# A change to a kernel

A Trainium2 kernel in raw Bass. Each change is traced through the code before it is run; then its result is given, and at the end why.

## The inputs

From the reference program:

~~~python
D_MODEL = 1024
BATCH = 1
SEQ = 256
DEPTH = 2
HEAD_DIM = 64
HGRN_WIDTH = D_MODEL // 4
HGRN_HEADS = HGRN_WIDTH // HEAD_DIM
HGRN_KEY_DIM = HEAD_DIM
HGRN_VAL_DIM = HEAD_DIM
HGRN_KEY_WIDTH = HGRN_HEADS * HGRN_KEY_DIM
HGRN_CHUNK = 64
ATTN_WIDTH = 3 * D_MODEL // 8
ATTN_HEADS = ATTN_WIDTH // HEAD_DIM
DILATED_PAIRS = ((128, 1), (512, 4), (2048, 16))
ATTN_BLOCK = 128
NUM_BUCKETS = 32
MAX_DISTANCE = 2048
SSM_WIDTH = D_MODEL - HGRN_WIDTH - ATTN_WIDTH
SSM_HEADS = SSM_WIDTH // HEAD_DIM
SSM_GROUPS = 2
SSM_STATE = 128
SSM_CONV = 4
SSM_CHUNK = 64
SSM_CONV_CH = SSM_WIDTH + 2 * SSM_GROUPS * SSM_STATE
MIX_WIDTH = HGRN_WIDTH + ATTN_WIDTH + SSM_WIDTH
IN_SIZES = (HGRN_KEY_WIDTH, HGRN_KEY_WIDTH, HGRN_WIDTH, HGRN_WIDTH, ATTN_WIDTH, ATTN_WIDTH, ATTN_WIDTH, SSM_WIDTH, SSM_CONV_CH, SSM_HEADS)
IN_COLS = 2 * HGRN_KEY_WIDTH + 2 * HGRN_WIDTH + 3 * ATTN_WIDTH + SSM_WIDTH + SSM_CONV_CH + SSM_HEADS
PEER_HEADS = 8
PEER_NKEYS = 128
PEER_DKEY = 128
def setup_inputs(seed=0):
    out = dict(first_inputs(seed))
    for name, value in second_inputs(seed + 1).items():
        if name != "x":
            out[name + "_2"] = value
    return out
def setup_inputs(seed=0):
    import zlib
    import numpy as np
    out = dict(_drawn_inputs(seed))
    spreads = {}
    factors = {'hgrn_norm_w': 6.446,
     'q_norm_w': 8.0,
     'k_norm_w': 8.0,
     'rel_bias': 3.554,
     'ssm_d': 5.503,
     'ssm_norm_w': 3.073,
     'ffn_norm_w': 8.0,
     'peer_w_query': 2.682,
     'peer_sub_keys': 2.692,
     'peer_down': 2.978,
     'peer_up': 2.681,
     'norm_mix_2': 4.598,
     'norm_ffn_2': 2.954,
     'norm_final_2': 8.21,
     'rg_conv_b_2': 3.059,
     'rg_b_a_2': 29.031,
     'rg_b_x_2': 22.028,
     'nsa_b_gate_2': 64.0,
     'nsa_pe_k_2': 64.0,
     'nsa_pe_v_2': 64.0}
    for name, (base, spread) in spreads.items():
        noise = np.random.default_rng([zlib.crc32(name.encode()), seed]).standard_normal(out[name].shape)
        drawn = base * np.exp(spread * noise) if base else spread * noise
        out[name] = jnp.asarray(drawn.astype(out[name].dtype))
    for name, factor in factors.items():
        out[name] = (out[name] * factor).astype(out[name].dtype)
    return out
~~~

## The kernel

This version passes the check below. Parts that the changes do not touch are left out, as marked.

~~~python
from contextlib import ExitStack
import numpy as np
import concourse.bass as bass
from concourse import mybir
F32 = mybir.dt.float32
U32 = mybir.dt.uint32
U8 = mybir.dt.uint8
ALU = mybir.AluOpType
ACT = mybir.ActivationFunctionType
AX = mybir.AxisListType
P = 128
T = 256
TT = T // P
D = 1024
KD = D // P
DEPTH = 2
# ... lines 17 to 27 left out
NKEYS = 128
HYBRID_BLOCKS = 11
NSA_BLOCKS = 9
RG_BLOCKS_N = 7
# ... lines 32 to 37 stand in the diff
MAX_DISTANCE = 2048
NH = 16
NG = 4
# ... lines 41 to 63 left out
CHOICE_AT = 57
KEY_BANKS = ((2, 3), (6, 7), (4, 5), (6, 7))
LATE_ROWS_AT = 48
# ... lines 67 to 73 stand in the diff
    s = slot_of(section, b)
    earlier = sum(slot_of(n, i) == s for n in range(section) for i in range(SECTION_BLOCKS[n]))
# ... lines 76 to 98 left out
class Chain:
    def __init__(self, eng, sem):
        self.eng, self.sem, self.n = eng, sem, 0
    def begin(self, sem):
        self.sem, self.n = sem, 0
    def add(self, ins):
        self.n += 1
        ins.then_inc(self.sem, 1)
    def sync(self):
        self.eng.wait_ge(self.sem, self.n)
# ... lines 109 to 111 left out
def program(nc, I, out):
    ctx = ExitStack()
    with ctx:
        def sb(n, s, d=F32):
            return ctx.enter_context(nc.sbuf_tensor(n, s, d))
        ring = sb("weight_ring", [P, SLOTS * SLOT])
        X = sb("residual", [P, TT, D])
        HT = sb("hidden_T", [P, KD, T])
# ... lines 120 to 139 left out
        bank = [ctx.enter_context(nc.psum_tensor(f"bank{i}", [P, 512], F32)) for i in range(8)]
# ... lines 141 to 194 left out
        XN = at4(TT, D)
# ... lines 196 to 239 left out
        ncol = at6(16)
# ... lines 241 to 247 left out
        mlp_more = at7(MLP_RING - 4, 2048)
        WSUM = at7(2, 4, 512)
        ASUM = at7(2, 4, P)
        act_c = at7(4, T)
        act_g = at7(2, T)
# ... lines 253 to 260 stand in the diff
        YST = stat[:, 184:196]
        front_names = (
            "norm_squares norm_mean norm_root norm_scaled norm_turned norm_hidden "
            "proj_done proj_out_act proj_out_dve out_added "
# ... lines 265 to 274 left out
        section_names = "hidden_ready stream_added dve_chain".split()
# ... lines 276 to 286 left out
        S = {n: ctx.enter_context(nc.semaphore(n)) for n in front_names + "nsa_copied nsa_gates nsa_loaded nsa_query nsa_aside nsa_part_added final_out".split()}
        section_own = [{} for _ in range(DEPTH + 2)]
        for early in range(DEPTH):
            for n, first in enumerate(section_names + step_names + peer_names):
                later = (section_names + mlp_names + late_names[early].split())[n:n + 1]
                sem = ctx.enter_context(nc.semaphore("_or_".join([f"{first}_in_{early}"] + [f"{name}_in_{DEPTH + early}" for name in later])))
                section_own[early][first] = sem
                for name in later:
                    section_own[DEPTH + early][name] = sem
# ... lines 296 to 312 left out
        block = ctx.enter_context(nc.Block())
        def enter(section):
            S.update(section_own[section])
        @block.sync
        def _(sp):
            def block(n, b, load):
                s = slot_of(n, b)
                sp.dma_start(ring[:, s * SLOT:(s + 1) * SLOT], load(b)).then_inc(block_loaded[s], 16)
            def dense(n, load, loaded=SLOTS):
                for b in range(loaded, SECTION_BLOCKS[n]):
                    if b >= SLOTS:
                        sp.wait_ge(S["proj_done"], 2 * (b - SLOTS + 1) + 2 * (b == HYBRID_BLOCKS - 1))
                    block(n, b, load)
            def clear(group):
                for name in group:
                    sp.sem_clear(S[name])
            def clear_section(section):
                for sem in section_own[section].values():
                    sp.sem_clear(sem)
            def mixer_loads():
                sp.dma_start(TOEP, bass.AP(tensor=toep_dram.tensor, offset=0, ap=[[1, P], [384, AH], [1, T]])).then_inc(
# ... lines 334 to 355 stand in the diff
                    r, earlier = buffer_of(l, i), earlier_in_buffer(l, i)
                    if not earlier:
                        sp.wait_ge(S["proj_done"], 2 * last_in_slot[r // 2] + 2)
                    elif earlier[-1] < PAIRS // 2:
                        sp.wait_ge(S["hidden_ready"], 2 * (earlier[-1] + 1))
                    else:
                        sp.wait_ge(S["step_used"], earlier[-1] + 1 - PAIRS // 2)
                    sp.dma_start(ring[:, r * 2048:(r + 1) * 2048], load(i)).then_inc(S[f"step_loaded{r}"], 16)
                    if i == PAIRS // 2 + 16:
                        sp.wait_ge(S["hidden_kept"], kept(NKEYS - 1))
                        sp.wait_ge(S["gated"], GROUPS)
# ... lines 367 to 371 left out
                sp.wait_ge(S["late_gated"], NKEYS - 1 - CUT[0])
                sp.wait_ge(S["pair_added"], TILES - GBUF)
                for b in range(SLOTS):
                    if b:
                        sp.wait_ge(S["step_used"], PAIRS // 2 - 4 + 2 * b)
# ... lines 377 to 380 left out
            sp.dma_start(X[:, 0, :], x[:, 0, :]).then_inc(rows_loaded[0], 16)
            sp.dma_start(X[:, 1, :], x[:, 1, :]).then_inc(rows_loaded[1], 16)
            sp.dma_start(ident[:], I["c_ident"]).then_inc(first_loaded, 16)
            block(0, 0, hybrid_block[0])
            for dst, name in ((lball, "lower_bounds_in"), (arena[:, 30300:31324].rearrange("p (l t) -> p l t", t=P), "c_masks"),
                              (causal, "c_causal"), (anti, "c_anti"), (iota, "c_iota")):
                sp.dma_start(dst[:], I[name]).then_inc(const_loaded, 16)
            sp.dma_start(arena[0:NUM_BUCKETS + 1, 31600:31600 + AH], I["rel_bias_aug"]).then_inc(const_loaded, 16)
            sp.dma_start(arena[0:NUM_BUCKETS + 1, 31700:31700 + 384], I["c_bucket"]).then_inc(const_loaded, 16)
            sp.wait_ge(block_loaded[0], 16)
            block(0, 1, hybrid_block[0])
            block(0, 2, hybrid_block[0])
            sp.wait_ge(bias_ready, 1)
            sp.dma_start(toep_dram, arena[0:AH, 32200:32200 + 384]).then_inc(bias_stored, 16)
            sp.wait_ge(bias_stored, 16)
# ... lines 396 to 400 left out
            sp.wait_ge(S["back_turned"], TT)
# ... lines 402 to 405 left out
            sp.wait_ge(S["back_turned"], TT)
            enter(2)
            for dst, name in ((ncol, "cols_nsa"), (nrow, "rows_nsa"), (ZC[:, :, 2, 0:32], "pe_nsa"), (W2, "w2_nsa"), (dcon, "c_distance"),
                              (valid, "c_valid")):
                src = I[name].partition_broadcast(P) if name == "rows_nsa" else I[name]
                sp.dma_start(dst, src).then_inc(S["nsa_loaded"], 16)
# ... lines 412 to 417 left out
            for tt in range(TT):
                sp.wait_ge(S["final_out"], tt + 1)
                sp.dma_start(y[:, tt, :], XN[:, tt, :]).then_inc(out_stored, 16)
            sp.wait_ge(out_stored, 16 * TT)
        @block.tensor
        def _(pe):
            mm = nc.tensor.matmul
# ... lines 425 to 440 stand in the diff
            def turn_rows(src, turned):
                for tt in range(TT):
                    for kq in range(2):
                        for k in range(4):
                            last = turn(bank[tt * 2 + kq][:, k * P:(k + 1) * P],
                                        src[:, tt, (kq * 4 + k) * P:(kq * 4 + k + 1) * P])
                        last.then_inc(turned, 1)
            def blk(b):
                s = slot_of(section[0], b)
                pe.wait_ge(block_loaded[s], 16 * loads_until(section[0], b))
                if b >= 2:
                    pe.wait_ge(S["proj_out_act"], b - 1)
                    pe.wait_ge(S["proj_out_dve"], b - 1)
                return ring[:, s * SLOT:(s + 1) * SLOT].rearrange("p (k n) -> p k n", k=KD)
            def rows(b, src, n=512, between={}):
                w = blk(b)
                for tt in range(TT):
                    for k in range(KD):
                        last = mm(bank[4 + 2 * (b % 2) + tt][:, 0:n], src[:, k, tt * P:(tt + 1) * P], w[:, k, 0:n],
# ... lines 460 to 462 left out
                    last.then_inc(S["proj_done"], 1)
            def out_rows(first):
                w = [blk(first), blk(first + 1)]
                for tt in range(TT):
                    for c in range(2):
# ... lines 468 to 470 left out
                        last.then_inc(S["proj_done"], 1)
            def out_halves(first, src, ready):
                w = [blk(first), blk(first + 1)]
                for k0 in (0, KD // 2):
                    pe.wait_ge(ready, k0 + KD // 2)
                    for tt in range(TT):
                        for c in range(2):
                            for k in range(k0, k0 + KD // 2):
                                last = mm(bank[4 + 2 * ((first + c) % 2) + tt][:], src[:, k, tt * P:(tt + 1) * P], w[c][:, k, :],
                                          start=k == 0, stop=k == KD - 1)
                            if k0:
                                last.then_inc(S["proj_done"], 1)
            def columns(b, tiles=4, small=0, between={}):
                w = blk(b)
                for j in range(tiles + bool(small)):
                    m = P if j < tiles else small
                    for k in range(KD):
                        last = mm(bank[4 + 2 * (b % 2) + j // 2][0:m, (j % 2) * T:(j % 2 + 1) * T],
                                  w[:, k, j * P:j * P + m], HT[:, k, :], start=k == 0, stop=k == KD - 1)
                        if k < KD - 1 and (j, k) in between:
# ... lines 491 to 531 stand in the diff
            for _ in range(16):
                mm(bank[5][:, 0:P], pick8[:], pick8[:], start=True, stop=True)
            pe.wait_ge(first_loaded, 16)
            def hybrid(l):
                subk = subks[:, l, :]
                norm(0, 5 if l else None)
                def level(lv):
                    pe.wait_ge(S["level_qk"], lv + 1)
                    if lv == 0:
                        pe.wait_ge(S["proj_out_act"], 1)
# ... lines 542 to 555 left out
                def hgrn_product():
                    pe.wait_ge(S["level_kept"], 9)
                    pe.wait_ge(S["proj_out_act"], 4)
# ... lines 559 to 698 left out
                w_out = [blk(7), blk(8)]
# ... lines 700 to 708 left out
                out_part(1, 0, early)
                pe.wait_ge(S["mix_T"], 5)
# ... lines 711 to 717 stand in the diff
                    if m == 0:
                        pe.wait_ge(params_loaded, 80)
# ... lines 720 to 722 left out
                    for h in range(4):
                        for c in range(2):
                            last = mm(bank[KEY_BANKS[m][c]][:, h * P:(h + 1) * P],
                                      QT[64 * c:64 * c + 64, h0 + h, tt * P:(tt + 1) * P], subk[64 * c:64 * c + 64, :],
# ... lines 727 to 733 stand in the diff
                def token_rows():
                    pe.wait_ge(S["scores_copied"], 8)
                    pe.wait_ge(S["rows_repeated"], 2)
                    for n in range(2):
                        for k in range(KD):
                            last = turn(bank[4 + 2 * n + k // 4][:, (k % 4) * P:(k % 4 + 1) * P], REPEATED[:, n, k, :])
                    last.then_inc(S["pair_rows"], 1)
                def hidden(s):
# ... lines 742 to 748 left out
                    for k in range(KD):
                        last = mm(bank[s % 3][:, 0:DT_TOK], w[:, k * P:(k + 1) * P], HT[:, k, 0:DT_TOK],
                                  start=k == 0, stop=k == KD - 1)
                    last.then_inc(S["hidden_ready"], 1)
# ... lines 753 to 816 left out
                pe.sem_inc(S["down_done"], 1)
# ... lines 818 to 830 left out
            norm(0, 5)
            columns(0, between=hidden_last(0))
            for b in (1, 2):
                columns(b)
            w = blk(3)
# ... lines 836 to 846 left out
                    last.then_inc(S["rg_gates"], 1)
            pe.wait_ge(S["rg_gates"], KD)
# ... lines 849 to 860 stand in the diff
                    for k in range(KD):
                        mm(bank[b - 1][:, tt * 256:(tt + 1) * 256], HT[:, k, tt * P:(tt + 1) * P], w[:, k, 256:512],
                           start=k == 0, stop=k == KD - 1)
                for n in range(2):
                    for k in range(KD):
                        last = mm(bank[4 + 2 * (b % 2) + n][:, 0:T], w[:, k, n * P:(n + 1) * P], HT[:, k, :],
                                  start=k == 0, stop=k == KD - 1)
                    last.then_inc(S["proj_done"], 1)
            rows(3, HT, 48)
            w1 = blk(4).rearrange("p k n -> p (k n)").rearrange("p (w r n) -> p w r n", w=2, r=32)
            pe.wait_ge(S["nsa_loaded"], 16 * 6)
# ... lines 872 to 879 left out
            def cmp_taken():
                pe.wait_ge(S["cmp_hidden"], 4)
                pe.sem_inc(S["proj_done"], 2)
# ... lines 883 to 890 left out
            def nsa_scores(n, br):
                if n or br:
                    pe.wait_ge(S["nsa_biased"], 4 * n + 2 * br)
                if br == 0:
                    if n < 2:
                        pe.wait_ge(S["proj_out_act"], 6)
# ... lines 897 to 934 left out
                    pe.sem_inc(S["proj_done"], 2)
# ... lines 936 to 996 left out
            for c in range(2):
                out_part(0, c, (KD - 1,), out_bank(0, c), False, True).then_inc(S["proj_done"], 1)
# ... lines 999 to 1005 stand in the diff
            for l in range(DEPTH):
                enter(l)
                pool.wait_ge(S["norm_hidden"], 8)
                for n, (t0, t1) in enumerate(((GT0, T), (GT1, GT0))):
                    tokens, times = t1 - t0, P // (t1 - t0)
                    nc.gpsimd.tensor_copy(REPEATED[:, n].rearrange("p k (r t) -> p k r t", t=tokens),
                                          HT[:, :, t0:t1].unsqueeze(2).broadcast_to([P, KD, times, tokens])).then_inc(
# ... lines 1013 to 1055 left out
                    gather(j)
            for section in range(DEPTH, DEPTH + 2):
                enter(section)
# ... lines 1059 to 1069 stand in the diff
            def norm(count, added=None):
                for tt in range(TT):
                    for c in range(2):
                        if added is None:
                            act.wait_ge(rows_loaded[tt], 16)
                        else:
                            act.wait_ge(added, 2 * tt + c + 1)
                        A(JUNK[:, tt, c * 512:(c + 1) * 512], X[:, tt, c * 512:(c + 1) * 512], ACT.Square,
                          accum_out=SST[:, 16 + 2 * tt + c:17 + 2 * tt + c]).then_inc(S["norm_squares"], 1)
                    act.wait_ge(S["norm_mean"], count * TT + tt + 1)
                    A(SST[:, 4 + tt:5 + tt], SST[:, 2 + tt:3 + tt], ACT.Sqrt).then_inc(S["norm_root"], 1)
# ... lines 1081 to 1088 stand in the diff
            act.dma_start(pcols[:], I["cols_h"].rearrange("l p c -> p l c")).then_inc(cols_loaded, 16)
            for l in range(DEPTH):
                act.dma_start(prows[:, l, :], I["rows_h"][l].partition_broadcast(P)).then_inc(params_loaded, 16)
# ... lines 1092 to 1096 left out
            def hybrid(l):
                pdt = pdts[:, l, :]
                norm(0, section_own[l - 1]["stream_added"] if l else None)
# ... lines 1100 to 1103 left out
                act.wait_ge(S["proj_done"], 2)
# ... lines 1105 to 1119 left out
                act.wait_ge(S["proj_out_act"], 4)
# ... lines 1121 to 1132 left out
                act.wait_ge(S["proj_out_act"], 7)
# ... lines 1134 to 1191 left out
                def pair(j):
# ... lines 1193 to 1196 left out
                    A(cpair[:, u:u + 1], cpair[:, u:u + 1], ACT.Copy, scale=picked[:, 1, j:j + 1]).then_inc(S["pair_weight"], 1)
                j = 0
                for s in range(HALF):
# ... lines 1200 to 1207 left out
                    if s == CHOICE_AT:
                        for w in range(3):
                            act.wait_ge(S["choice_turned"], w + 1)
                            A(IT[:, w, :], bank[3 + w][:, 0:DT_TOK], ACT.Copy).then_inc(S["choice_T"], 1)
# ... lines 1212 to 1230 left out
                while j < TILES:
                    if j == LATE_ROWS_PAIR:
                        act.wait_ge(S["pair_rows"], 6)
                        for q in range(2):
                            A(GX[0:TILES2, 0, q * 512:(q + 1) * 512], bank[2 + q][0:TILES2, :], ACT.Copy).then_inc(S["pair_rows"], 1)
                    if j == LATE_ROWS_PAIR + 14:
                        act.wait_ge(S["pair_rows"], 9)
                        for q in range(2):
                            A(GX[:, 0, q * 512:(q + 1) * 512], bank[2 + q][:], ACT.Copy).then_inc(S["pair_rows"], 1)
# ... lines 1240 to 1243 left out
                for q in range(2):
                    A(OT[:, 2 * q:2 * q + 2, :].rearrange("p a b -> p (a b)"), bank[4 + q][:, 0:2 * DT_TOK], ACT.Copy).then_inc(
                        S["down_copied"], 1)
            def stream_act():
                for i in range(STEPS_MLP):
                    act.wait_ge(S["hidden_ready"], i + 1)
                    if i >= 2:
                        act.wait_ge(S["hidden_gated"], i - 1)
                    A(act_g[:, i % 2, :], hidden_bank(i)[:, 0:T], ACT.Relu).then_inc(S["hidden_act"], 1)
                act.wait_ge(S["product_done"], 1)
                A(OUT1, bank[1][:], ACT.Copy).then_inc(S["hidden_act"], 1)
            for l in range(DEPTH):
                enter(l)
                hybrid(l)
            enter(DEPTH)
            norm(0, section_own[DEPTH - 1]["stream_added"])
            act.wait_ge(S["dt_bent"], 1)
            A(rt[:, 1, :], rt[:, 0, :], ACT.Exp).then_inc(S["dt_exp"], 1)
            act.sem_inc(S["proj_out_act"], 2)
            def gelu_half(b, tiles):
                for half in range(2):
                    act.wait_ge(S["proj_done"], 2 * b + 1 + half)
                    last = A(YG[:, tiles + 2 * half:tiles + 2 * half + 2, :].rearrange("p a b -> p (a b)"),
                             bank[4 + 2 * (b % 2) + half][:], ACT.Gelu_apprx_tanh)
                last.then_inc(S["proj_out_act"], 1)
            gelu_half(2, 0)
            act.wait_ge(S["rg_half"], 1)
            for c in range(KD):
                act.wait_ge(S["rg_gates"], c + 1)
                for g, dst in enumerate((RG_R, RG_I)):
                    A(dst[:, c, :], bank[c % 4][:, g * T:(g + 1) * T], ACT.Sigmoid,
# ... lines 1275 to 1277 left out
            act.sem_inc(S["proj_out_act"], 1)
# ... lines 1279 to 1288 left out
            for b in (1, 2):
                act.wait_ge(S["proj_done"], 2 * b + 1)
                A(VS[:, b - 1, :, :, 0:HD].rearrange("p t g d -> p (t g) d"), bank[b - 1][:].rearrange("p (n d) -> p n d", d=HD), ACT.Copy)
                A((KS[:, 0, :] if b == 1 else KW[:, 0, NC:NC + T]), bank[4 + 2 * (b % 2)][:, 0:T], ACT.Copy).then_inc(
# ... lines 1293 to 1296 left out
            act.sem_inc(S["proj_out_act"], 1)
# ... lines 1298 to 1304 left out
            act.sem_inc(S["proj_out_act"], 1)
# ... lines 1306 to 1320 left out
            def heads_T(k):
                act.wait_ge(S["mix_turned"], k + 1)
                A(OAT[:, k, :], bank[3][:, 0:T], ACT.Copy).then_inc(S["mix_T"], 1)
            nsa_probs(0)
            nsa_probs(1)
            for p in range(NH // 2):
# ... lines 1327 to 1333 left out
                if p < 4:
                    act.wait_ge(S["nsa_aside"], p + 1)
                    A(Q8[:, 4 + p, :], bank[2][:, 0:T], ACT.Copy, scale=HD ** -0.5).then_inc(S["nsa_query"], 1)
                if p == 3:
                    act.wait_ge(S["nsa_query"], 4)
                    act.sem_inc(S["proj_out_act"], 1)
# ... lines 1340 to 1345 left out
        def _(dve):
            V = nc.vector
            chain = Chain(dve, section_own[0]["dve_chain"])
            link, add, sync = chain.link, chain.add, chain.sync
            def bc(ap, shape):
                return ap.broadcast_to(shape)
            def norm_rows(count, tt, weights=None):
                half = SST[:, 16 + 2 * tt:18 + 2 * tt]
                dve.wait_ge(S["norm_squares"], 4 * count + 2 * tt + 1)
                link(V.tensor_scalar(SST[:, tt:tt + 1], half[:, 0:1], 1.0 / D, EPS, ALU.mult, ALU.add))
                dve.wait_ge(S["norm_squares"], 4 * count + 2 * tt + 2)
                V.scalar_tensor_tensor(SST[:, 2 + tt:3 + tt], half[:, 1:2], 1.0 / D, SST[:, tt:tt + 1], ALU.mult, ALU.add).then_inc(
                    S["norm_mean"], 1)
                dve.wait_ge(S["norm_root"], TT * count + tt + 1)
                link(V.reciprocal(SST[:, 6 + tt:7 + tt], SST[:, 4 + tt:5 + tt]))
                if weights is not None:
                    V.scalar_tensor_tensor(XN[:, tt, :], X[:, tt, :], SST[:, 6 + tt:7 + tt], weights, ALU.mult, ALU.mult).then_inc(
                        S["final_out"], 1)
                    return
                for kq in range(2):
                    V.tensor_scalar(XN[:, tt, kq * 512:(kq + 1) * 512], X[:, tt, kq * 512:(kq + 1) * 512], SST[:, 6 + tt:7 + tt], None,
                                    ALU.mult).then_inc(S["norm_scaled"], 1)
# ... lines 1368 to 1395 stand in the diff
            def log1p_exp(x, e, r, z, z2, p, done):
                link(V.tensor_scalar(r, e, 2.0, None, ALU.add))
# ... lines 1398 to 1405 left out
                link(V.scalar_tensor_tensor(done, x, 0.0, p, ALU.max, ALU.add))
            V.memset(stat[:, 253:254], 1.0).then_inc(one_ready, 1)
            V.memset(pick8[:], 0.0).then_inc(one_ready, 1)
            def hybrid(l):
# ... lines 1410 to 1412 left out
                norm(0, pcol[:, 0:8])
                if l == 0:
# ... lines 1415 to 1420 left out
                    V.tensor_tensor(lball[:], lball[:], bc(lo.unsqueeze(1), [P, DEPTH, 2]), ALU.subtract).then_inc(bounds_done, 1)
# ... lines 1422 to 1432 left out
                    V.tensor_copy(pick8[:].rearrange("p (a b) -> p a b", b=8), ident[:, 0:8].unsqueeze(1).broadcast_to([P, 16, 8])).then_inc(
                        bounds_done, 1)
                    dve.wait_ge(bounds_done, 10)
                    V.tensor_reduce(fold[:, 120:128], ident[:].rearrange("p (a b) -> p b a", b=8), AX.X, ALU.add).then_inc(bounds_done, 1)
# ... lines 1437 to 1448 left out
                dve.sem_inc(S["proj_out_dve"], 1)
# ... lines 1450 to 1701 left out
                def choose(n, tile):
# ... lines 1703 to 1754 left out
                    for c, (pf, key) in enumerate(((PAF, N1), (PBF, N2))):
# ... lines 1756 to 1758 left out
                        done = 3 * n + c + 1
# ... lines 1760 to 1788 left out
                dve.sem_inc(S["pack_ready"], 1)
# ... lines 1790 to 1793 left out
                dve.sem_inc(S["routing_done"], 1)
# ... lines 1795 to 1828 left out
                for tt in range(TT):
                    dve.wait_ge(S["back_turned"], tt + 1)
                    for q in range(2):
                        V.tensor_tensor(X[:, tt, q * 512:(q + 1) * 512], X[:, tt, q * 512:(q + 1) * 512], bank[2 * tt + q][:],
                                        ALU.add).then_inc(S["stream_added"], 1)
            def stream_dve():
                for p in range(MLP_PAIRS):
                    i, j = 2 * p, 2 * p + 1
                    b = [mlp_buffer(n)[:, D + c * 512:D + (c + 1) * 512] for n in (i, j) for c in range(2)]
                    a = [act_c[:, n % 4, tt * P:(tt + 1) * P] for tt in range(TT) for n in (i, j)]
                    asum, wsum = ASUM[:, p % 2], WSUM[:, p % 2]
# ... lines 1840 to 1846 stand in the diff
                    V.tensor_tensor(wsum[:, 1, :], b[3], wsum[:, 0, :], ALU.subtract).then_inc(S["combined"], 1)
                    dve.wait_ge(S["combined"], 8 * p + 3)
                    V.tensor_tensor(wsum[:, 3, :], b[2], wsum[:, 1, :], ALU.subtract).then_inc(S["combined"], 1)
                    for n in (i, j):
                        dve.wait_ge(S["hidden_act"], n + 1)
# ... lines 1852 to 1854 left out
                    V.tensor_tensor(asum[:, 0, :], a[2], a[3], ALU.add).then_inc(S["combined"], 1)
                    V.tensor_tensor(asum[:, 2, :], a[0], a[2], ALU.subtract).then_inc(S["combined"], 1)
                    dve.wait_ge(S["combined"], 8 * p + 5)
                    V.tensor_tensor(asum[:, 1, :], asum[:, 0, :], a[0], ALU.subtract).then_inc(S["combined"], 1)
                    dve.wait_ge(S["combined"], 8 * p + 7)
                    V.tensor_tensor(asum[:, 3, :], a[1], asum[:, 1, :], ALU.subtract).then_inc(S["combined"], 1)
                x = [X[:, tt, c * 512:(c + 1) * 512] for tt in range(TT) for c in range(2)]
                dve.wait_ge(S["hidden_act"], STEPS_MLP + 1)
                dve.wait_ge(S["product_done"], 2)
                V.tensor_tensor(OUT2[:, 0, :], bank[2][:], OUT1, ALU.add).then_inc(S["out_parts"], 1)
# ... lines 1865 to 1885 stand in the diff
                hybrid(l)
            enter(DEPTH)
            chain.begin(S["dve_chain"])
# ... lines 1889 to 1891 left out
            norm(0, rcol[:, 0:8])
            rw = rcol[:, 16:48].rearrange("p (c j) -> p c j", j=4)
            for n in range(4):
                b, half = n // 2, n % 2
                dve.wait_ge(S["proj_done"], n + 1)
# ... lines 1897 to 1907 left out
                dve.sem_inc(S["conv_done"], 1)
                if half:
                    dve.sem_inc(S["proj_out_dve"], 1)
# ... lines 1911 to 1914 left out
            dve.sem_inc(S["proj_out_dve"], 3)
# ... lines 1916 to 1926 left out
            def states(q):
# ... lines 1928 to 1932 left out
                dve.wait_ge(S["proj_out_act"], (3, 5)[q])
# ... lines 1934 to 1940 left out
            link(V.reciprocal(rec[1], rec[1]))
            decays(1)
# ... lines 1943 to 1955 stand in the diff
                V.tensor_copy((KS[:, 1, :] if b == 1 else KW[:, 1, NC:NC + T]), bank[5 + 2 * (b % 2)][:, 0:T]).then_inc(
                    S["proj_out_dve"], 1)
            for tt in range(TT):
                dve.wait_ge(S["proj_done"], 7 + tt)
                V.tensor_tensor(GATE[:, tt, :], bank[6 + tt][:, 0:48], nrow[:, 0:48], ALU.add).then_inc(S["nsa_gates"], 1)
            dve.wait_ge(S["nsa_gates"], 2)
            dve.sem_inc(S["proj_out_dve"], 1)
# ... lines 1963 to 1967 left out
            dve.sem_inc(S["cmp_biased"], 1)
# ... lines 1969 to 1971 left out
            add(V.tensor_tensor(GV[:, :, 4:6], g4[:, :, 0, :], bc(valid.unsqueeze(1), [P, NH, 2]), ALU.mult))
# ... lines 1973 to 1977 left out
            dve.sem_inc(S["cmp_copied"], 1)
            dve.sem_inc(S["proj_out_dve"], 1)
# ... lines 1980 to 1997 left out
            def nsa_combine(h):
# ... lines 1999 to 2003 left out
                V.tensor_tensor(cm, o[:, :, 0:HD], bc(r.unsqueeze(2), [P, 6, HD]), ALU.mult).then_inc(S["nsa_copied"], 1)
                dve.wait_ge(S["nsa_copied"], h + 1)
                V.tensor_reduce(OA[:, :, h * HD:(h + 1) * HD], cm.rearrange("p (b t) d -> p t d b", t=2), AX.X, ALU.add).then_inc(
# ... lines 2007 to 2012 left out
            dve.wait_ge(S["proj_done"], 12)
            V.tensor_scalar(Q8[:, 2:4, :].rearrange("p a b -> p (a b)"), bank[7][:], HD ** -0.5, None, ALU.mult).then_inc(S["proj_out_dve"], 1)
            dve.sem_inc(S["proj_out_dve"], 1)
            for p in range(NH // 2):
# ... lines 2017 to 2029 left out
                if p >= 4:
                    tt, c = (p - 4) // 2, p % 2
                    dve.wait_ge(S["nsa_aside"], p + 1)
                    V.tensor_tensor(X[:, tt, c * 512:(c + 1) * 512], X[:, tt, c * 512:(c + 1) * 512], bank[2][:], ALU.add).then_inc(
                        S["nsa_part_added"], 1)
# ... lines 2035 to 2040 stand in the diff
    exact = NUM_BUCKETS // 2
    d = np.maximum(dist, 1).astype(np.float32)
    large = exact + (np.log(d / exact) / np.log(MAX_DISTANCE / exact) * (NUM_BUCKETS - exact)).astype(np.int32)
# ... lines 2044 to 2085 left out
def layouts(a):
# ... lines 2087 to 2100 left out
    up = a["peer_up"].reshape(DEPTH, NKEYS, NKEYS, D).transpose(0, 2, 1, 3)
    pairs = lambda v: v.reshape(DEPTH, NKEYS // 2, 2, P, D).transpose(0, 1, 3, 2, 4).reshape(DEPTH, NKEYS // 2, P, 2 * D)
# ... lines 2103 to 2122 left out
    up = a["mlp_w_up_2"].reshape(2, KD, P, f, P).transpose(0, 3, 2, 1, 4).reshape(2, f, P, D)
# ... lines 2124 to 2135 left out
~~~

## The check

Each version is built for the chip and then run in the instruction-level simulator with its race detector on. The run must end, and the outputs must be finite and agree with the reference within bounds. A version can fail by a data race, a semaphore race, a deadlock, NaN or inf, wrong values, a read of memory that it has not written, or a refusal by the build. The simulator fills memory that was never written with NaN and refuses most reads of bytes that still belong to an earlier tile.

## Change 1, to the kernel above

~~~diff
--- before.py
+++ after.py
@@ -32,6 +32,8 @@
 STEPS_MLP = 32
 MLP_PAIRS = STEPS_MLP // 2
 MLP_RING = 8
+MLP_FIRST = 2
+MLP_LAST_ORDER = (0, 1, 2, 4, 5, 3, 6)
 RING = 4
 NEG = -1.0e30
 NUM_BUCKETS = 32
@@ -67,7 +69,7 @@
 LATE_ROWS_PAIR = 70
 PAIRS = NKEYS
 SECTION_BLOCKS = (HYBRID_BLOCKS, HYBRID_BLOCKS, RG_BLOCKS_N, NSA_BLOCKS)
-SLOT_ORDER = ((0, 1, 2), (2, 1, 0), (2, 1, 0), (0, 1, 2))
+SLOT_ORDER = ((0, 1, 2), (2, 1, 0), (2, 1, 0), (1, 2, 0))
 def slot_of(section, b):
     return SLOT_ORDER[section][b % SLOTS]
 def loads_until(section, b):
@@ -253,8 +255,10 @@
         OUT1, OUT2 = at7(512), at7(3, 512)
         assert at7.at <= 24576
         hidden_bank = lambda i: bank[(0, 7, 6)[i] if i < 3 else 0]
+        def mlp_loaded(i):
+            return S[f"mlp_loaded{(i + MLP_FIRST) % MLP_RING}"]
         def mlp_buffer(i):
-            r = i % MLP_RING
+            r = (i + MLP_FIRST) % MLP_RING
             return ring[:, r * 2048:(r + 1) * 2048] if r < 4 else mlp_more[:, r - 4, :]
         SST = stat[:, 0:24]
         HST = stat[:, 160:184]
@@ -334,22 +338,25 @@
                     S["toeplitz_loaded"], 16)
                 sp.dma_start(sel[0:SH, :, :], I["c_sel"]).then_inc(S["sel_loaded"], 16)
             def stream(n, load, ahead=None):
-                sp.wait_ge(S["proj_done"], 2 * SECTION_BLOCKS[n])
+                sp.wait_ge(S["proj_done"], 2 * SECTION_BLOCKS[n] - 4)
                 for i in range(STEPS_MLP):
+                    if i == 2:
+                        sp.wait_ge(S["proj_done"], 2 * SECTION_BLOCKS[n])
                     if i >= MLP_RING:
                         sp.wait_ge(S["pair_used"], (i - MLP_RING) // 2 + 1)
-                    sp.dma_start(mlp_buffer(i), load(i)).then_inc(S[f"mlp_loaded{i % MLP_RING}"], 16)
+                    sp.dma_start(mlp_buffer(i), load(i)).then_inc(mlp_loaded(i), 16)
                     if ahead and i == MLP_RING:
                         sp.wait_ge(S["hidden_ready"], 1)
                         sp.wait_ge(S["hidden_act"], 1)
                         sp.wait_ge(S["hidden_gated"], 1)
                         clear(front_names)
                         clear_section(n - 1)
-                        block(n + 1, 2, ahead)
+                        block(n + 1, 1, ahead)
                 if ahead:
-                    for b in range(2):
-                        sp.wait_ge(S["pair_used"], MLP_PAIRS - 3 + b)
-                        block(n + 1, b, ahead)
+                    sp.wait_ge(S["pair_used"], MLP_PAIRS - 3)
+                    block(n + 1, 0, ahead)
+                    sp.wait_ge(S["product_done"], 7)
+                    block(n + 1, 2, ahead)
             def peer(l, load, ahead):
                 last_in_slot = {slot_of(l, b): b for b in range(HYBRID_BLOCKS)}
                 for i in range(PAIRS):
@@ -425,16 +432,18 @@
             section = [0]
             def turn(o, i, n=P):
                 return nc.tensor.transpose(o, i, ident[0:n, 0:n])
+            def norm_tile(count, tt):
+                for kq in range(2):
+                    pe.wait_ge(S["norm_scaled"], 4 * count + 2 * tt + kq + 1)
+                    for k in range(4):
+                        last = turn(bank[tt * 2 + kq][:, k * P:(k + 1) * P],
+                                    XN[:, tt, (kq * 4 + k) * P:(kq * 4 + k + 1) * P])
+                    last.then_inc(S["norm_turned"], 1)
             def norm(count, spare=1):
                 for _ in range(0 if spare is None else 12):
                     mm(bank[spare][:, 0:P], ident[:], ident[:], start=True, stop=True)
                 for tt in range(TT):
-                    for kq in range(2):
-                        pe.wait_ge(S["norm_scaled"], 4 * count + 2 * tt + kq + 1)
-                        for k in range(4):
-                            last = turn(bank[tt * 2 + kq][:, k * P:(k + 1) * P],
-                                        XN[:, tt, (kq * 4 + k) * P:(kq * 4 + k + 1) * P])
-                        last.then_inc(S["norm_turned"], 1)
+                    norm_tile(count, tt)
             def hidden_last(count):
                 pe.wait_ge(S["norm_hidden"], 4 * count + 3)
                 return {(0, 3): lambda: pe.wait_ge(S["norm_hidden"], 4 * count + 4)}
@@ -491,41 +500,62 @@
                             between[j, k]()
                     if j % 2:
                         last.then_inc(S["proj_done"], 1)
+            def columns_by_tile(b, count):
+                w = blk(b)
+                for tt in range(TT):
+                    norm_tile(count, tt)
+                    for j in range(4):
+                        for k in range(KD):
+                            if j == 0 and k % 4 == 0:
+                                pe.wait_ge(S["norm_hidden"], 4 * count + 2 * tt + k // 4 + 1)
+                            last = mm(bank[4 + 2 * (b % 2) + j // 2][:, (j % 2) * T + tt * P:(j % 2) * T + (tt + 1) * P],
+                                      w[:, k, j * P:(j + 1) * P], HT[:, k, tt * P:(tt + 1) * P], start=k == 0, stop=k == KD - 1)
+                        if tt and j % 2:
+                            last.then_inc(S["proj_done"], 1)
             def stream():
                 def up(i):
-                    pe.wait_ge(S[f"mlp_loaded{i % MLP_RING}"], 16 * (i // MLP_RING + 1))
-                    if i >= 3:
-                        pe.wait_ge(S["hidden_act"], i)
+                    pe.wait_ge(mlp_loaded(i), 16 * (i // MLP_RING + 1))
+                    pe.wait_ge(S["hidden_act"], i)
                     w = mlp_buffer(i)
-                    if i == 0:
-                        pe.wait_ge(S["norm_hidden"], 7)
                     for k in range(KD):
-                        if i == 0 and k == KD // 2:
-                            pe.wait_ge(S["norm_hidden"], 8)
                         last = mm(hidden_bank(i)[:, 0:T], w[:, k * P:(k + 1) * P], HT[:, k, :],
                                   start=k == 0, stop=k == KD - 1)
                     last.then_inc(S["hidden_ready"], 1)
+                def first_ups():
+                    for tt in range(TT):
+                        norm_tile(1, tt)
+                        for i in range(3):
+                            pe.wait_ge(mlp_loaded(i), 16)
+                            if i == 1 and tt == 0:
+                                pe.wait_ge(S["out_added"], 4)
+                            w = mlp_buffer(i)
+                            for k in range(KD):
+                                if i == 0 and k % 4 == 0:
+                                    pe.wait_ge(S["norm_hidden"], 4 + 2 * tt + k // 4 + 1)
+                                last = mm(hidden_bank(i)[:, tt * P:(tt + 1) * P], w[:, k * P:(k + 1) * P], HT[:, k, tt * P:(tt + 1) * P],
+                                          start=k == 0, stop=k == KD - 1)
+                            if tt:
+                                last.then_inc(S["hidden_ready"], 1)
                 def products(p):
                     a = [act_c[:, (2 * p + j) % 4, tt * P:(tt + 1) * P] for tt in range(TT) for j in range(2)]
                     b = [mlp_buffer(2 * p + j)[:, D + c * 512:D + (c + 1) * 512] for j in range(2) for c in range(2)]
                     asum, wsum = ASUM[:, p % 2], WSUM[:, p % 2]
+                    pairs = ((a[0], b[0]), (asum[:, 1, :], wsum[:, 1, :]), (asum[:, 0, :], wsum[:, 0, :]), (asum[:, 2, :], wsum[:, 2, :]),
+                             (a[1], b[2]), (asum[:, 3, :], b[3]), (a[3], wsum[:, 3, :]))
                     pe.wait_ge(S["hidden_gated"], 2 * p + 2)
-                    for n, (lhs, rhs) in enumerate(((a[0], b[0]), (asum[:, 1, :], wsum[:, 1, :]), (asum[:, 0, :], wsum[:, 0, :]),
-                                                    (asum[:, 2, :], wsum[:, 2, :]), (a[1], b[2]), (asum[:, 3, :], b[3]),
-                                                    (a[3], wsum[:, 3, :]))):
+                    for n in range(7) if p < MLP_PAIRS - 1 else MLP_LAST_ORDER:
                         if n == 1:
                             pe.wait_ge(S["combined"], 8 * (p + 1))
                         if n == 4 and p + 1 < MLP_PAIRS:
                             up(2 * p + 3)
-                        last = mm(bank[1 + n][:], lhs, rhs, start=p == 0, stop=p == MLP_PAIRS - 1)
+                        last = mm(bank[1 + n][:], *pairs[n], start=p == 0, stop=p == MLP_PAIRS - 1)
                         if p == MLP_PAIRS - 1:
                             last.then_inc(S["product_done"], 1)
                     if p < MLP_PAIRS - 1:
                         last.then_inc(S["pair_used"], 1)
-                up(0)
-                up(1)
+                first_ups()
                 for p in range(MLP_PAIRS):
-                    if p + 1 < MLP_PAIRS:
+                    if 0 < p < MLP_PAIRS - 1:
                         up(2 * p + 2)
                     products(p)
             pe.wait_ge(one_ready, 2)
@@ -711,7 +741,6 @@
                 for tt in range(TT):
                     for c in range(2):
                         out_part(tt, c, (2, 3, 4)).then_inc(S["proj_done"], 1)
-                norm(1)
                 def keys(m):
                     pe.wait_ge(S["proj_out_act"], 10 if m == 0 else 11)
                     pe.wait_ge(S["proj_out_dve"], 10 if m == 0 else 11)
@@ -727,7 +756,7 @@
                                       start=True, stop=True)
                             if h == 3:
                                 last.then_inc(S["key_scores"], 1)
-                columns(9, between=hidden_last(1))
+                columns_by_tile(9, 1)
                 columns(10, between={(0, 3): lambda: keys(0)})
                 peer(l, keys)
             def peer(l, keys):
@@ -849,12 +878,11 @@
             pe.sem_inc(S["proj_done"], 2)
             columns(4)
             out_halves(5, RG_Y, S["rg_state"])
-            norm(1)
             stream()
             section[0] = DEPTH + 1
             enter(DEPTH + 1)
-            norm(0, 0)
-            columns(0, between=hidden_last(0))
+            pe.wait_ge(section_own[DEPTH]["stream_added"], 2)
+            columns_by_tile(0, 0)
             for b in (1, 2):
                 w = blk(b)
                 for tt in range(TT):
@@ -999,7 +1027,6 @@
             out_part(1, 1, late, out_bank(1, 1), True, False)
             for c in range(2):
                 out_part(1, c, (KD - 1,), out_bank(1, c), False, True).then_inc(S["proj_done"], 1)
-            norm(1)
             stream()
         @block.gpsimd
         def _(pool):
@@ -1059,11 +1086,10 @@
                 x = [X[:, tt, c * 512:(c + 1) * 512] for tt in range(TT) for c in range(2)]
                 pool.wait_ge(S["hidden_act"], STEPS_MLP + 1)
                 nc.gpsimd.tensor_tensor(x[0], x[0], OUT1, ALU.add).then_inc(S["out_summed"], 1)
+                pool.wait_ge(S["out_parts"], 1)
+                nc.gpsimd.tensor_tensor(x[2], x[2], OUT2[:, 0, :], ALU.add).then_inc(S["out_summed"], 1)
                 pool.wait_ge(S["out_parts"], 2)
                 nc.gpsimd.tensor_tensor(x[3], x[3], OUT2[:, 1, :], ALU.add).then_inc(S["out_summed"], 1)
-                nc.gpsimd.tensor_tensor(x[1], x[1], OUT2[:, 1, :], ALU.add).then_inc(S["out_summed"], 1)
-                pool.wait_ge(S["out_parts"], 3)
-                nc.gpsimd.tensor_tensor(x[2], x[2], OUT2[:, 2, :], ALU.add).then_inc(S["out_summed"], 1)
         @block.scalar
         def _(act):
             A = nc.scalar.activation
@@ -1081,8 +1107,8 @@
             def root_ahead():
                 A(stat[:, 254:255], stat[:, 253:254], ACT.Sqrt)
             def norm_added():
+                act.sem_inc(S["proj_out_act"], 2)
                 norm(1, S["out_added"])
-                act.sem_inc(S["proj_out_act"], 2)
             def out_half(b, dst, half=0, **kw):
                 act.wait_ge(S["proj_done"], 2 * b + 1 + half)
                 A(dst, bank[4 + 2 * (b % 2) + half][:, 0:dst.free_size()], ACT.Copy, **kw).then_inc(S["proj_out_act"], 1)
@@ -1368,28 +1394,26 @@
             def norm(count, weights):
                 for tt in range(TT):
                     norm_rows(count, tt)
-                turned_out(S["norm_turned"], S["norm_hidden"], 4 * count, weights)
+                for tt in range(TT):
+                    turned_out(count, tt, weights)
             def norm_added(first, weights):
                 for tt in range(TT):
                     for c in range(2):
                         dve.wait_ge(S["proj_done"], 2 * first + 2 * tt + c + 1)
                         V.tensor_tensor(X[:, tt, c * 512:(c + 1) * 512], X[:, tt, c * 512:(c + 1) * 512],
                                         bank[4 + 2 * ((first + c) % 2) + tt][:], ALU.add).then_inc(S["out_added"], 1)
-                    norm_rows(1, tt)
+                    if tt == 0:
+                        norm_rows(1, 0)
                 dve.wait_ge(S["out_added"], 4)
                 dve.sem_inc(S["proj_out_dve"], 2)
-                turned_out(S["norm_turned"], S["norm_hidden"], 4, weights)
-            def turned_out(turned, done, base, weights=None):
-                for n in range(4):
-                    tt, kq = n // 2, n % 2
-                    dve.wait_ge(turned, base + n + 1)
-                    dst = HT[:, kq * 4:kq * 4 + 4, tt * P:(tt + 1) * P]
-                    src = bank[n][:].rearrange("p (k t) -> p k t", k=4)
-                    if weights is None:
-                        V.tensor_copy(dst, src).then_inc(done, 1)
-                    else:
-                        V.tensor_tensor(dst, src, bc(weights[:, kq * 4:kq * 4 + 4].unsqueeze(2), [P, 4, P]),
-                                        ALU.mult).then_inc(done, 1)
+                turned_out(1, 0, weights)
+                norm_rows(1, 1)
+                turned_out(1, 1, weights)
+            def turned_out(count, tt, weights):
+                for kq in range(2):
+                    dve.wait_ge(S["norm_turned"], 4 * count + 2 * tt + kq + 1)
+                    V.tensor_tensor(HT[:, kq * 4:kq * 4 + 4, tt * P:(tt + 1) * P], bank[2 * tt + kq][:].rearrange("p (k t) -> p k t", k=4),
+                                    bc(weights[:, kq * 4:kq * 4 + 4].unsqueeze(2), [P, 4, P]), ALU.mult).then_inc(S["norm_hidden"], 1)
             def out_half(b, dst):
                 dve.wait_ge(S["proj_done"], 2 * b + 2)
                 V.tensor_copy(dst, bank[5 + 2 * (b % 2)][:, 0:dst.free_size()]).then_inc(S["proj_out_dve"], 1)
@@ -1840,7 +1864,7 @@
                     if p >= 2:
                         dve.wait_ge(S["pair_used"], p - 1)
                     for n in (i, j):
-                        dve.wait_ge(S[f"mlp_loaded{n % MLP_RING}"], 16 * (n // MLP_RING + 1))
+                        dve.wait_ge(mlp_loaded(n), 16 * (n // MLP_RING + 1))
                     V.tensor_tensor(wsum[:, 0, :], b[1], b[0], ALU.subtract).then_inc(S["combined"], 1)
                     V.tensor_tensor(wsum[:, 2, :], b[3], b[1], ALU.subtract).then_inc(S["combined"], 1)
                     dve.wait_ge(S["combined"], 8 * p + 1)
@@ -1865,21 +1889,27 @@
                 dve.wait_ge(S["out_parts"], 1)
                 dve.wait_ge(S["product_done"], 3)
                 V.tensor_tensor(OUT2[:, 1, :], bank[3][:], OUT2[:, 0, :], ALU.add).then_inc(S["out_parts"], 1)
+                dve.wait_ge(S["out_parts"], 2)
+                V.tensor_tensor(x[1], x[1], OUT2[:, 1, :], ALU.add).then_inc(S["out_parts"], 1)
                 dve.wait_ge(S["product_done"], 4)
-                V.tensor_tensor(OUT2[:, 2, :], bank[4][:], OUT2[:, 0, :], ALU.add).then_inc(S["out_parts"], 1)
+                dve.wait_ge(S["out_summed"], 1)
+                V.tensor_tensor(x[0], x[0], bank[5][:], ALU.add).then_inc(S["stream_added"], 1)
+                dve.wait_ge(S["product_done"], 5)
+                dve.wait_ge(S["out_parts"], 3)
+                dve.wait_ge(S["stream_added"], 1)
+                V.tensor_tensor(x[1], x[1], bank[6][:], ALU.add).then_inc(S["stream_added"], 1)
+                dve.wait_ge(S["product_done"], 6)
                 dve.wait_ge(S["out_summed"], 2)
-                add(V.tensor_tensor(x[3], x[3], bank[4][:], ALU.add))
-                dve.wait_ge(S["product_done"], 5)
-                V.tensor_tensor(x[0], x[0], bank[5][:], ALU.add).then_inc(S["stream_added"], 1)
-                dve.wait_ge(S["product_done"], 6)
+                V.tensor_tensor(x[2], x[2], bank[4][:], ALU.add).then_inc(S["out_parts"], 1)
+            def second_tile():
+                x = [X[:, 1, c * 512:(c + 1) * 512] for c in range(2)]
+                dve.wait_ge(S["product_done"], 7)
+                dve.wait_ge(S["out_parts"], 4)
+                dve.wait_ge(S["stream_added"], 2)
+                V.tensor_tensor(x[0], x[0], bank[7][:], ALU.add).then_inc(S["stream_added"], 1)
                 dve.wait_ge(S["out_summed"], 3)
-                V.tensor_tensor(x[1], x[1], bank[6][:], ALU.add).then_inc(S["stream_added"], 1)
-                dve.wait_ge(S["product_done"], 7)
-                dve.wait_ge(S["out_summed"], 4)
-                sync()
-                dve.wait_ge(S["stream_added"], 2)
-                dve.sem_inc(S["stream_added"], 1)
-                V.tensor_tensor(x[2], x[2], bank[7][:], ALU.add).then_inc(S["stream_added"], 1)
+                dve.wait_ge(S["stream_added"], 3)
+                V.tensor_tensor(x[1], x[1], bank[4][:], ALU.add).then_inc(S["stream_added"], 1)
             for l in range(DEPTH):
                 enter(l)
                 chain.begin(S["dve_chain"])
@@ -1943,13 +1973,18 @@
             states(1)
             norm_added(5, rcol[:, 8:16])
             stream_dve()
+            chain.begin(section_own[DEPTH + 1]["dve_chain"])
+            dve.wait_ge(S["nsa_loaded"], 16 * 6)
+            norm_rows(0, 0)
+            turned_out(0, 0, ncol[:, 0:8])
+            second_tile()
             enter(DEPTH + 1)
-            chain.begin(S["dve_chain"])
-            dve.wait_ge(S["nsa_loaded"], 16 * 6)
+            norm_rows(0, 1)
+            turned_out(0, 1, ncol[:, 0:8])
             add(V.memset(ZC[:, :, 2, 32:T], 0.0))
             add(V.memset(VS[:, :, :, :, HD:HD + 1].rearrange("p b t g d -> p (b t g) d"), 1.0))
             add(V.memset(VC[0:NC, :, HD:HD + 1], 1.0))
-            norm(0, ncol[:, 0:8])
+            sync()
             out_half(0, ZC[:, 1, 0:2, :].rearrange("p a b -> p (a b)"))
             for b in (1, 2):
                 dve.wait_ge(S["proj_done"], 2 * b + 2)
@@ -2035,6 +2070,7 @@
             nsa_combine(NH - 1)
             norm_added(7, ncol[:, 8:16])
             stream_dve()
+            second_tile()
             for tt in range(TT):
                 norm_rows(2, tt, nrow[:, 48:48 + D])
 def t5_bucket(dist):
~~~

### Trace

1. Hunks in order.
 - `MLP_FIRST`, `MLP_LAST_ORDER`: new constants; the last pair's products run in the order 0,1,2,4,5,3,6.
 - `SLOT_ORDER[3]` becomes (1,2,0).
 - `mlp_loaded`, `mlp_buffer`: buffer index shifted by 2.
 - SP `stream`: first two loads start at proj_done 2B-4; the early loads of the next section change to block 1, then 0, then 2.
 - PE `norm_tile`, `columns_by_tile`, `first_ups`: turning and projection per token tile, banks 0-3 and 4-7.
 - PE section code: `norm(1)` and `norm(0, 0)` removed; `stream_added >= 2` added before section 3.
 - GpSimd: three adds instead of four, new `out_summed` counts.
 - ACT `norm_added`: `sem_inc` moved ahead of the norm.
 - DVE `norm_added`, `turned_out`: per tile.
 - DVE `stream_dve`, `second_tile`: new output sums, banks 4 to 7, `out_parts`, `stream_added`.
 - DVE section 3: norm of tile 0 before `second_tile`.

2. Ring: does the early load hit a block still in use? `mlp_buffer(0)` and `(1)` give r=2,3, ring columns 4096:8192, which is slot 1 with 4096 columns a block (KD*512). Section 2 has 7 blocks in order (2,1,0): block 4 in slot 1, 5 in slot 0, 6 in slot 2. The wait is proj_done 10, after block 4. Section 3 in order (1,2,0): block 6 in slot 1, 7 in slot 2, 8 in slot 0, wait 14. The last two blocks avoid slot 1 both times. Loads 6 and 7 (r=0,1, slot 0) come after `if i == 2: sp.wait_ge(S["proj_done"], 2 * SECTION_BLOCKS[n])`.

3. Next section's blocks: block 1 goes to slot 2, whose block 6 is finished. Block 0 goes to slot 1; its last stream users are i=24,25, pair 12, so `pair_used` 13 = MLP_PAIRS-3 is right. Block 2 goes to slot 0, used by i=30,31 in pair 15, and `product_done` 7 is the last product. The mapping (i+2)%8 is one to one, so 16*(i//8+1) still counts each semaphore properly.

4. Could `clear(front_names)` at i=8 meet a live wait? It needs `hidden_ready` 1, which `first_ups` increments only at tt=1, i=0, after its waits on `norm_scaled` 8, `norm_hidden` 8 and `out_added` 4. ACT's first `hidden_act` stands after its norm. The PE waits left over in the stream name `mlp_loaded`, `hidden_act`, `hidden_gated` and `combined`. DVE's gating lines are only partly printed. No front wait remains in the printed PE or ACT stream code.

5. `columns_by_tile(9, 1)` in a hybrid section: can `blk(9)` deadlock? It wants `proj_out_act` 8 and `proj_out_dve` 8. ACT now posts its 2 before its norm. DVE posts 2 after `out_added` 4 and before `turned_out(1, 0, weights)`, so nothing DVE needs from PE norm turning stands before it. PE then turns tile 0, DVE fills HT tile 0, then scales tile 1, then PE turns tile 1. The chain moves on. Banks 6 and 7 were read by the adds counted in `out_added` 4.

6. Accumulation: a start clears the bits of the whole bank, as the Trainium skill's PSUM page states, and leaves the data. Bank 6 takes groups (tt0,j0) at 0:128, (tt0,j1) at 256:384, (tt1,j0) at 128:256, (tt1,j1) at 384:512, each with eight matmuls in a row before the next starts. A cleared bit of a finished group costs nothing. `norm_hidden` thresholds 4c+1, +2, +3, +4 match `turned_out`'s order of tt, kq.

7. `first_ups`: hidden banks 0, 7, 6. Bank 0 is rewritten after `norm_hidden` 5, when DVE has read it. Bank 7 waits `out_added` 4. Later `up(3)` runs in pair 0 at n=4 and waits `hidden_act` 3, which also protects banks 5, 6 and 7 from products 4 to 6. Pairs 1 to 14 issue up(4) to up(31), 32 in total with the first three and up(3).

8. Output sums. With the new order, `product_done` 4 is bank 5, 5 is bank 6, 6 is bank 4, 7 is bank 7. x[0]=OUT1+bank5; x[1]=OUT2[1]+bank6; x[2]=OUT2[0]+bank4+bank7; x[3]=OUT2[1]+bank4. These are the same sums as before. GpSimd's adds on x[0], x[2], x[3] are waited for as `out_summed` 1, 2, 3. `stream_added` runs 1, 2, then 3, 4 in `second_tile`. So bank 4 is read twice by DVE: once at the end of `stream_dve` for x[2], and again in `second_tile`: `V.tensor_tensor(x[1], x[1], bank[4][:], ALU.add)`.

9. Which PE work stands next to that second read at the change from section 2 to 3? After the last product, PE does `pe.wait_ge(section_own[DEPTH]["stream_added"], 2)` and then `columns_by_tile(0, 0)`. `blk(0)` waits only for `block_loaded`; with b=0 the branch `if b >= 2` is skipped. `norm_tile(0, 0)` writes banks 0 and 1 after `norm_scaled` 1 and 2. Then for tt=0, j=0 the target is `bank[4 + 2 * (b % 2) + j // 2]` = bank 4, columns 0:128, after `norm_hidden` 1.

10. Is bank 4 free by then? DVE's program order is `stream_dve()`, `norm_rows(0, 0)`, `turned_out(0, 0, ncol[:, 0:8])`, `second_tile()`. `norm_hidden` 1 is posted by the first instruction of `turned_out(0, 0)`, which stands before the second read of bank 4. PE is thus released to write bank 4 before DVE issues that read; DVE first has its kq=1 copy and the bank 7 add, and it waits for `product_done` 7, `out_summed` 3 and `stream_added` 3.

11. Does some other PE wait order it? The next is `norm_hidden` 2 at k=4, again from `turned_out(0, 0)`. All of tt=0, j=0..3 (banks 4 and 5) precedes `norm_tile(0, 1)`, whose `norm_scaled` 3 would be the first signal after `second_tile`. `stream_added` 2 covers the reads of banks 5 and 6, but neither read of bank 4. In the removed code `norm(0, 0)` and `hidden_last(0)` required `norm_hidden` 3 before any column matmul; that came after both adds to tile 1. Nothing printed replaces it for bank 4.

12. Effect: PE writes bank 4 columns 0:128 and 256:384, and DVE reads all 512 columns with no order between them. The Trainium skill's PSUM page makes simultaneous access by two engines to one bank and quadrant a collision; even without overlap the product could be overwritten by the projection, spoiling x[3].

13. Remaining places. `dve_chain` of section 3 shares section 1's semaphore, cleared at i=8 before load 9, which DVE has waited for. Bank 7 is not touched by block 0. XN's place against the at7 region lies in omitted lines. The end of section 3 runs `second_tile` with no later PE work.

14. Weighing: the unordered pair on bank 4 at the entry to section 3 holds on every schedule, because no semaphore links DVE's second read to PE's write. Wrong values would be its consequence, but the race detector should see the pair first. Forecast: a data race on PSUM bank 4.

Verdict before the run: it fails with a data race (chance of passing: 4 in 100).

### Result

The version failed with a semaphore race.

~~~text
SemaphoreRace: PE (I-8203) waits for semaphore $107 proj_out_act >= 5, which can be met by Activation (I-13935) (incremented it to 5) and also by Activation (I-13937) (incremented it to 7): on hardware the wait may pass after either.
~~~

## Trying a fix

PE waits in `blk(6)` of section 2 for `proj_out_act` 5. I-13935, which brings 5, is likely the block 4 Gelu; I-13937, which brings 7, is the 2 in ACT's `norm_added`. The change moved that `sem_inc` ahead of `norm(1, S["out_added"])`, so it follows neither PE's wait nor the Gelu's completion. Behind the whole norm it would deadlock: tile 1's mean needs tile 0's turning, which stands behind `blk(9)`. Waiting for `out_added` 1 suffices: DVE posts it after its own `states(1)` wait and after PE's `proj_done` 11, behind both `blk` calls. The same wait serves `norm_added` everywhere. Steps 10 and 11 name a second gap, bank 4; PE must wait for `stream_added` 4 before section 3's first column matmul.

~~~diff
--- before.py
+++ after.py
@@ -501,8 +501,10 @@
                     if j % 2:
                         last.then_inc(S["proj_done"], 1)
-            def columns_by_tile(b, count):
+            def columns_by_tile(b, count, banks_read=None):
                 w = blk(b)
                 for tt in range(TT):
                     norm_tile(count, tt)
+                    if banks_read and tt == 0:
+                        banks_read()
                     for j in range(4):
                         for k in range(KD):
@@ -883,5 +885,5 @@
             enter(DEPTH + 1)
             pe.wait_ge(section_own[DEPTH]["stream_added"], 2)
-            columns_by_tile(0, 0)
+            columns_by_tile(0, 0, lambda: pe.wait_ge(section_own[DEPTH]["stream_added"], 4))
             for b in (1, 2):
                 w = blk(b)
@@ -1108,4 +1110,5 @@
                 A(stat[:, 254:255], stat[:, 253:254], ACT.Sqrt)
             def norm_added():
+                act.wait_ge(S["out_added"], 1)
                 act.sem_inc(S["proj_out_act"], 2)
                 norm(1, S["out_added"])
~~~

The increment to 7 now follows PE's and DVE's waits for 5, and ACT already waited for `out_added` 1 next, so no cycle arises. Before the `stream_added` 4 wait PE has turned tile 0, all that DVE needs from it to reach `second_tile`; both reads of bank 4 then precede the projection. No count changes. The remaining risk is another unordered pair in left-out lines, such as XN or the early norm's overlap with the stream's buffers. Chance of passing: 73 in 100.

The patched version passed the check.

The run confirms that both waits together satisfy the check; neither was tested alone, and the patched version was not run on a chip. The patch cures the printed slip, though the Gelu of block 4 is a guess at left-out lines. "Behind the whole norm it would deadlock" holds for the hybrid sections, where `blk(9)` exists. The bank 4 wait gives up overlap: bank 5's tile 0 columns also wait for `second_tile`.

## Why change 1 failed

The rule that decides the case: an increment that a wait did not count, and that can meet it in place of a counted one, is safe only when it is ordered after the wait, or after the increments that the wait counted. The message reports that neither order holds: two increments can each meet one wait. The Trainium skill's PSUM page gives the reason that program order on ACT is not enough: a sequencer increment waits only for dispatch of the earlier instruction, not for its completion. The 2 can land while the activation before it still runs.

Before the change the waits inside `norm(1, S["out_added"])` stood between the two increments.

Block 6 writes banks 4 and 5, the banks of block 4, so if block 4 is what is still being read, a chip would be harmed too: overwritten data or a collision (not run).

The trace in hindsight. Step 5 went wrong. It quoted the move ("ACT now posts its 2 before its norm") but asked only whether `blk(9)` could deadlock, and only in a hybrid section. It did not list the `out_added` waits that the increment skipped, nor repeat the count for section 2.

Steps 9 to 11, on bank 4 at the entry to section 3, hold against the printed code, but that place comes later than section 2, and the first run stopped earlier. The patched version orders that pair as well, so no run shows what the check would have reported for it. Step 14 ranked it first without looking for an earlier fault, so the verdict named failure rightly but the wrong kind: a data race, where the run reported a semaphore race.

To carry over. When a `sem_inc` is moved ahead of waits on its own engine, list those waits and check, in every section that calls the helper, whether the increment is still ordered after each wait that does not count it, or after the increments which that wait counts. Either order is enough. A sequencer increment placed after an engine instruction, with no wait that covers it and no explicit drain between them, does not show that instruction complete.
